# A change to a kernel

A Trainium2 kernel in Tile for eight cores. Each change is traced through the code before it is run; then its result is given, and at the end why.

## The inputs

From the reference program:

~~~python
D_MODEL = 1024
BATCH = 1
SEQ = 512
DEPTH = 2
GRID_W = 64
ROPE_THETA = 10000.0
Q_BLOCK = 128
EPS = 1e-6
N_MIXERS = 2
N_MEM = 256
MEM_HEADS = 4
MEM_HEAD_DIM = 128
MEM_W = MEM_HEADS * MEM_HEAD_DIM
MLA_HEADS = 8
MLA_Q_RANK = 384
MLA_KV_RANK = 256
MLA_NOPE = 128
MLA_ROPE = 64
MLA_V = 128
MLA_IN_W = MLA_Q_RANK + MLA_KV_RANK + MLA_ROPE
GQA_HEADS = 8
GQA_KV_HEADS = 2
GQA_HEAD_DIM = 128
GQA_Q_W = GQA_HEADS * GQA_HEAD_DIM
GQA_KV_W = GQA_KV_HEADS * GQA_HEAD_DIM
GQA_IN_W = GQA_Q_W + 2 * GQA_KV_W
MIX_W = MLA_HEADS * MLA_V + MEM_W
D_FF = -(-8 * D_MODEL // (3 * 256)) * 256
kernel_name = "hybrid_mla_gqa_memory_encoder"
_drawn_inputs = setup_float32
def setup_float32(seed: int = 0) -> dict:
    key = jax.random.key(0)
    ks = iter(jax.random.split(key, 32))
    n_mla = (DEPTH + 1) // 2
    n_gqa = DEPTH // 2
    def w(shape, fan_in):
        return jax.random.normal(next(ks), shape, jnp.float32) * (fan_in ** -0.5)
    def gain(shape):
        return 1.0 + 0.05 * jax.random.normal(next(ks), shape, jnp.float32)
    return {
        "x": jax.random.normal(next(ks), (BATCH, SEQ, D_MODEL), jnp.float32),
        "mem": jax.random.normal(next(ks), (BATCH, N_MEM, D_MODEL), jnp.float32),
        "mem_norm": gain((D_MODEL,)),
        "norm_mix": gain((DEPTH, D_MODEL)),
        "norm_ffn": gain((DEPTH, D_MODEL)),
        "w_out": w((DEPTH, MIX_W, D_MODEL), MIX_W),
        "w_mem_kv": w((DEPTH, D_MODEL, 2 * MEM_W), D_MODEL),
        "memq_norm": gain((DEPTH, MEM_HEAD_DIM)),
        "memk_norm": gain((DEPTH, MEM_HEAD_DIM)),
        "w_gate_up": w((DEPTH, D_MODEL, 2 * D_FF), D_MODEL),
        "w_down": w((DEPTH, D_FF, D_MODEL), D_FF),
        "mla_w_in": w((n_mla, D_MODEL, MLA_IN_W + MEM_W), D_MODEL),
        "mla_q_a_norm": gain((n_mla, MLA_Q_RANK)),
        "mla_w_q_b": w((n_mla, MLA_Q_RANK, MLA_HEADS * (MLA_NOPE + MLA_ROPE)), MLA_Q_RANK),
        "mla_kv_a_norm": gain((n_mla, MLA_KV_RANK)),
        "mla_w_kv_b": w((n_mla, MLA_KV_RANK, MLA_HEADS * (MLA_NOPE + MLA_V)), MLA_KV_RANK),
        "mla_q_norm": gain((n_mla, MLA_NOPE + MLA_ROPE)),
        "mla_k_norm": gain((n_mla, MLA_NOPE + MLA_ROPE)),
        "gqa_w_in": w((n_gqa, D_MODEL, GQA_IN_W + MEM_W), D_MODEL),
        "gqa_q_norm": gain((n_gqa, GQA_HEAD_DIM)),
        "gqa_k_norm": gain((n_gqa, GQA_HEAD_DIM)),
    }
def setup_float32(seed=0):
    import zlib
    import numpy as np
    out = dict(_drawn_inputs(seed))
    spreads = {}
    factors = {'mem_norm': 8.0,
     'norm_mix': 5.588,
     'memq_norm': 8.0,
     'memk_norm': 8.0,
     'mla_q_a_norm': 8.0,
     'mla_kv_a_norm': 8.0,
     'mla_q_norm': 8.0,
     'mla_k_norm': 8.0,
     'gqa_q_norm': 8.0,
     'gqa_k_norm': 8.0}
    for name, (base, spread) in spreads.items():
        noise = np.random.default_rng([zlib.crc32(name.encode()), seed]).standard_normal(out[name].shape)
        drawn = base * np.exp(spread * noise) if base else spread * noise
        out[name] = __import__('jax').numpy.asarray(drawn.astype(out[name].dtype))
    for name, factor in factors.items():
        out[name] = (out[name] * factor).astype(out[name].dtype)
    return out
def setup_inputs():
    return {k: jnp.asarray(v).astype(jnp.bfloat16) for k, v in setup_float32(0).items()}
~~~

## The kernel

This version passes the check below. Parts that the changes do not touch are left out, as marked.

~~~python
import numpy as np
import concourse.bass as bass
from concourse import mybir
from concourse.masks import make_identity
ALL = ("core_a", "core_b", "hbm")
F32 = mybir.dt.float32
F32R = mybir.dt.float32r
F16 = mybir.dt.float16
BF = mybir.dt.bfloat16
I32 = mybir.dt.int32
A = mybir.AluOpType
ACT = mybir.ActivationFunctionType
X = mybir.AxisListType.X
ET = mybir.EngineType
GROUPS = [list(range(8))]
EPS = 1e-6
def input_shard_spec():
    return {
        "x": (None, ALL, None),
        "mla_w_q_b": (None, None, ALL),
        "mla_w_kv_b": (None, None, ALL),
        "w_down": (None, ALL, None),
    }
SHARE = {}
for _tag, _names in {
    "A": "allcq allp0 allp1", "B": "mhl allsa", "Bh": "mg32 allh0 allh1", "C": "kq part0 part1 allsb", "E": "wm0 tab1",
    "F": "memt wm1", "G": "allkv acts0 payk acts1", "H": "sqk sqk1", "I": "sqq allkv1", "J": "xg0 qpt sqq1",
    "K": "allmq allr0 allr1", "N": "xT0 x2_0 x2_1", "O": "x1_0 x1_1", "sqx": "sqx0 sqx1 sq1", "xh": "xh0 xh1 xg1",
    "cat": "cat0 cat1", "rf": "rf0 rf1", "r2": "rd0 rd1", "vf": "vf0 vf1", "ao": "ao0 ao1", "xo": "xo tg fina",
    "xhl": "xhl finb", "tc_": "sqc t1_1", "tm": "tm_a paymq payq1", "tq": "tq t1_0", "allk": "allk allq1", "vt": "vt0 vt1",
    "q1": "t2_0 t2_1", "cg32": "cg32 k1", "x3b": "sqkm x3b",
}.items():
    for _n in _names.split():
        SHARE[_n] = _tag
def _rope_tables(dim):
    pos = np.arange(512)
    row, col = (pos // 64).astype(np.float32), (pos % 64).astype(np.float32)
    ad = dim // 2
    inv = np.float32(10000.0) ** (-np.arange(0, ad, 2, dtype=np.float32) / np.float32(ad))
    ar, ac = row[:, None] * inv, col[:, None] * inv
    c = np.concatenate([np.cos(ar), np.cos(ar), np.cos(ac), np.cos(ac)], 1)
    s = np.concatenate([-np.sin(ar), np.sin(ar), -np.sin(ac), np.sin(ac)], 1)
    return c.T.astype(np.float32), s.T.astype(np.float32)
def _partner(d, w):
    return d ^ w
def kernel(tc, ins, outs):
    nc = tc.nc
    V, S, P, T = nc.vector, nc.scalar, nc.gpsimd, nc.tensor
    pid = nc.sync.partition_id()
    cm, sm = _rope_tables(64)
    cg, sg = _rope_tables(128)
    d_mla = nc.inline_tensor(np.concatenate([cm, sm], 0), name="rope_mla")
    d_gqa = nc.inline_tensor(np.concatenate([cg, sg], 1).astype(np.float16), name="rope_gqa")
    perm = np.zeros((128, 256), np.float16)
# ... lines 55 to 60 left out
    with tc.sbuf_pool(name="w", bufs=1) as wp, tc.sbuf_pool(name="a", bufs=1) as ap, \
         tc.sbuf_pool(name="r", bufs=2) as rp, tc.psum_pool(name="ps", bufs=8) as pp, \
         tc.manual_schedule(engines={ET.PE, ET.Activation, ET.DVE, ET.SP}):
        def psum(dt=F32):
            n = 512 if dt == F32 else 1024
            return pp.tile([128, n], dt, name="ps", tag="ps")
        def sb(shape, dt, name):
            return ap.tile(shape, dt, name=name, tag=SHARE.get(name, name))
        def bc(ap2, n):
            return ap2.unsqueeze(2).to_broadcast([ap2.shape[0], ap2.shape[1], n])
        def mid(ap2, n):
            return ap2.unsqueeze(1).to_broadcast([ap2.shape[0], n, ap2.shape[1]])
        dma = nc.sync.dma_start
        xo = sb([128, 1024], BF, "xo")
        dma(out=xo[0:64, :], in_=ins["x"][0])
        G0 = sb([16, 128], BF, "G0")
        S.dma_start(out=G0[:], in_=ins["norm_mix"].rearrange("l (k p) -> (l k) p", p=128))
        junk = sb([128, 1024], BF, "junk")
        P.memset(junk[:], 0.0)
        G1 = sb([8, 128], BF, "G1")
        G2 = sb([32, 128], BF, "G2")
        V.memset(G1[:], 0.0)
        gcol = {("mix", 0): 40, ("mix", 1): 48}
        fill = {0: 0, 1: 0}
        def grow(eng, g, names, ap_, n, w=128):
            o = fill[g]
            eng(out=(G1, G2)[g][o:o + n, 0:w], in_=ap_)
            fill[g] += n
            for name, c in names:
                gcol[name] = o + c + (32 if g == 0 else 0)
        win0 = wp.tile([128, 8, 1280], BF, name="win0", tag="W2")
        src = ins["mla_w_in"][0].rearrange("(k p) n -> p k n", p=128)
        dma(out=win0[:, :, 0:320], in_=src[:, :, 384:704])
        grow(dma, 0, [("kva", 0)], ins["mla_kv_a_norm"][0].rearrange("(k p) -> k p", p=128), 2)
        grow(S.dma_start, 0, [("qa", 0)], ins["mla_q_a_norm"][0].rearrange("(k p) -> k p", p=128), 3)
        grow(S.dma_start, 0, [("qpe", 0)], ins["mla_q_norm"][:, 128:192], 1, 64)
        grow(S.dma_start, 0, [("kpe", 0)], ins["mla_k_norm"][:, 128:192], 1, 64)
        warm = sb([1, 2], F32, "warm")
        V.memset(warm[:], 0.0)
        S.activation(out=warm[:], in_=warm[:], func=ACT.Exp)
        dma(out=win0[:, :, 384:768], in_=src[:, :, 0:384])
        perms = sb([128, 2, 128], F16, "perms")
        dma(out=perms[:], in_=d_perm[:, :].rearrange("p (a n) -> p a n", a=2))
        tm_o = sb([128, 64], F32, "tm_o")
        dma(out=tm_o[:], in_=d_mla[:, bass.ds(pid * 64, 64)])
        wkv = wp.tile([128, 2, 256], BF, name="wkv")
        dma(out=wkv[:], in_=ins["mla_w_kv_b"][0].rearrange("(k p) n -> p k n", p=128))
        wq = wp.tile([128, 3, 256], BF, name="wq")
        dma(out=wq[:, :, 0:192], in_=ins["mla_w_q_b"][0].rearrange("(k p) n -> p k n", p=128))
        memt = sb([128, 2, 1024], BF, "memt")
        dma(out=memt[:], in_=ins["mem"][0].rearrange("(t p) n -> p t n", p=128))
        grow(dma, 1, [("mem", 0)], ins["mem_norm"].rearrange("(k p) -> k p", p=128), 8)
        grow(dma, 1, [(("ffn", 0), 0), (("ffn", 1), 8)], ins["norm_ffn"].rearrange("l (k p) -> (l k) p", p=128), 16)
        grow(dma, 1, [("memq", 0)], ins["memq_norm"][:, :], 2)
        grow(dma, 1, [("memk", 0)], ins["memk_norm"][:, :], 2)
        grow(dma, 1, [("qn", 0)], ins["mla_q_norm"][:, 0:128], 1)
        grow(dma, 1, [("kn", 0)], ins["mla_k_norm"][:, 0:128], 1)
        grow(dma, 1, [("gq", 0)], ins["gqa_q_norm"][:, :], 1)
        grow(dma, 1, [("gk", 0)], ins["gqa_k_norm"][:, :], 1)
        hm = sb([128, 2], F32, "hm")
        dma(out=hm[:], in_=d_mask[bass.ds(pid, 1), :, :].rearrange("a p o -> (a p) o"))
        tm_a = sb([128, 512], F32, "tm_a")
        dma(out=tm_a[:], in_=d_mla[:, :])
        wm = [sb([128, 8, 2, 128], BF, "wm0"), None]
        mcol = (pid % 4) * 128
        def load_wm(l):
            for i in range(2):
                dma(out=wm[l][:, :, i, :],
                    in_=ins["w_mem_kv"][l].rearrange("(k p) n -> p k n", p=128)[:, :, bass.ds(mcol + i * 512, 128)])
        id32 = sb([128, 128], F32, "id32")
        make_identity(nc, id32[:])
        idb = sb([128, 128], BF, "idb")
        V.tensor_copy(out=idb[:], in_=id32[:])
        idh = sb([128, 128], F16, "idh")
        V.tensor_copy(out=idh[:], in_=id32[:])
        onesb = sb([128, 128], BF, "onesb")
        V.memset(onesb[:], 1.0)
        onesr = sb([128, 128], F32R, "onesr")
        V.tensor_copy(out=onesr[:], in_=onesb[:])
        Mdup = sb([128, 128], F32, "Mdup")
        for a in range(2):
            for b in range(2):
                V.tensor_copy(out=Mdup[a * 64:a * 64 + 64, b * 64:b * 64 + 64], in_=id32[a * 64:a * 64 + 64, a * 64:a * 64 + 64])
        gains = sb([128, 56], F32, "gains")
        def gc(name, n):
            return gains[:, gcol[name]:gcol[name] + n]
        def rsqrt_steps(out, v):
            shp = list(v.shape)
            ti = rp.tile(shp, I32, name="rs_i")
            V.tensor_scalar(out=ti[:], in0=v.bitcast(I32), scalar1=1, scalar2=None, op0=A.logical_shift_right)
            yield
            V.tensor_scalar(out=out.bitcast(I32), in0=ti[:], scalar1=-1, scalar2=0x5F3759DF, op0=A.mult, op1=A.add)
            yield
            t = rp.tile(shp, F32, name="rs_t")
            for _ in range(2):
                V.tensor_mul(out=t[:], in0=out, in1=out)
                yield
                V.scalar_tensor_tensor(out=t[:], in0=t[:], scalar=-0.5, in1=v, op0=A.mult, op1=A.mult)
                yield
                V.scalar_tensor_tensor(out=out, in0=t[:], scalar=1.5, in1=out, op0=A.add, op1=A.mult)
                yield
        def rsqrt(out, v, *between):
            todo = list(between)
            for _ in rsqrt_steps(out, v):
                if todo:
                    todo.pop(0)()
            for f in todo:
                f()
        def warmers(n):
            ps = psum()
            for _ in range(n):
                T.matmul(ps[:], lhsT=junk[:, 0:128], rhs=junk[:, 0:512], start=True, stop=True)
        def collective(n, *dsts):
            return tc.collective(replica_groups=GROUPS, shared_outs=list(dsts), sems=n)
        def send(cc, i, dst, src_, pattern, kind="repeat"):
            inc = cc.remote_dma_broadcast_einops(dst, src_, remote_sem=cc.sems[i], **{kind: pattern})
            cc.wait_inc(cc.sems[i], inc, acquire=[dst])
        def gate(dst, src_):
            dma(out=dst, in_=src_)
        mhl = sb([128, 8, 256], F16, "mhl")
        ssm = sb([128, 2], F32, "ssm")
        mps = []
        def mem_t(mt):
            ps = psum(BF)
            for k in range(8):
                T.transpose(ps[:, k * 128:(k + 1) * 128], memt[:, mt, k * 128:(k + 1) * 128], idb[:])
            mps.append(ps)
        def mem_in(mt, h):
            V.tensor_mul(out=mhl[:, h * 4:h * 4 + 4, mt * 128:mt * 128 + 128], in0=mps[mt][:, h * 512:h * 512 + 512].rearrange("p (k t) -> p k t", k=4),
                         in1=bc(gc("mem", 8)[:, h * 4:h * 4 + 4], 128))
        def mem_ms(mt):
            S.activation(out=junk[:], in_=memt[:, mt, :], func=ACT.Square, accum_out=ssm[:, mt:mt + 1])
        def mem_k(l, ps):
            for k in range(8):
                T.matmul(ps[:, 0:256], lhsT=wm[l][:, k, 0, :], rhs=mhl[:, k, :], start=(k == 0), stop=(k == 7))
        def mem_v(l, ps):
            for mt in range(2):
                for k in range(8):
                    T.matmul(ps[:, 256 + mt * 128:384 + mt * 128], lhsT=mhl[:, k, mt * 128:mt * 128 + 128], rhs=wm[l][:, k, 1, :],
                             start=(k == 0), stop=(k == 7))
        def mem_k_stats(l, ps, misc):
            sqkm = sb([128, 256], F32R, "sqkm")
            S.activation(out=sqkm[:], in_=ps[:, 0:256], func=ACT.Square)
            for mt in range(2):
                T.matmul(misc[:, 256 + mt * 2:258 + mt * 2], lhsT=sqkm[:, mt * 128:mt * 128 + 128], rhs=onesr[:, 0:2], start=True, stop=True)
        def mem_k_chain(m, l, ps, misc, kdt):
# ... lines 207 to 216 left out
            hl = rp.tile([128, 2, 2], BF, name="sprd2")
# ... lines 218 to 222 left out
            rks = rp.tile([128, 256], F32, name="rks", bufs=1)
            S.copy(out=rks[:], in_=rkm)
            yield
            km = m["k"] = sb([128, 256], kdt, f"km{l}")
            V.scalar_tensor_tensor(out=km[:], in0=ps[:, 0:256], scalar=gmem[:, l:l + 1], in1=rks[:], op0=A.mult, op1=A.mult)
        def mem_vs(l, ps, rs):
            vm = sb([128, 2, 128], F16, f"vm{l}")
            for mt in range(2):
                S.mul(out=vm[:, mt], in_=ps[:, 256 + mt * 128:384 + mt * 128], mul=rs[:, 2 + mt:3 + mt])
            return vm
        def spread_mm(hl, n, ps):
            for t in range(n):
                for i in range(2):
                    T.matmul(ps[:, t * 128:(t + 1) * 128], lhsT=hl[:, i, t:t + 1].to_broadcast([128, 128]), rhs=idb[:],
                             start=(i == 0), stop=(i == 1))
            return ps[:, 0:n * 128]
        def spread(cols, n):
            hl = rp.tile([128, 2, n], BF, name=f"sprd{n}")
            V.tensor_copy(out=hl[:, 0], in_=cols)
            V.tensor_sub(out=hl[:, 1], in0=cols, in1=hl[:, 0])
            return spread_mm(hl, n, psum())
        def mem_s(m):
            m["s"] = psum()
            for b in range(2):
                T.matmul(m["s"][:, b * 256:(b + 1) * 256], lhsT=m["q"][:, b * 128:(b + 1) * 128], rhs=m["k"][:], start=True, stop=True)
        def mem_mx(m):
            ps3 = m["s"][:].rearrange("p (b w) -> p b w", b=2)
            mx = m["mx"] = rp.tile([128, 2], F32, name="mxm")
            V.reduce_max(out=mx[:], in_=ps3, axis=X)
            V.tensor_mul(out=mx[:], in0=mx[:], in1=m["sc"][:, 1])
        def mem_ex(m):
            m["sm"] = rp.tile([128, 2], F32, name="smm")
            pe = m["pe"] = rp.tile([128, 512], F16, name="pe")
            for b in range(2):
                S.activation(out=pe[:, b * 256:(b + 1) * 256], in_=m["s"][:, b * 256:(b + 1) * 256], func=ACT.Exp,
                             bias=m["mx"][:, b:b + 1], scale=m["sc"][:, 0, b:b + 1], accum_out=m["sm"][:, b:b + 1])
        def mem_nm(m):
            pe = m["pe"]
            rc = rp.tile([128, 2], F32, name="rcm")
            V.reciprocal(out=rc[:], in_=m["sm"][:])
            pr = rp.tile([128, 512], F16, name="pr")
            for b in range(2):
                V.tensor_scalar(out=pr[:, b * 256:(b + 1) * 256], in0=pe[:, b * 256:(b + 1) * 256], scalar1=rc[:, b:b + 1], scalar2=None, op0=A.mult)
            tp = m["tp"] = psum(F16)
            for j in range(4):
                T.transpose(tp[:, j * 128:(j + 1) * 128], pr[:, j * 128:(j + 1) * 128], idh[:])
        def mem_pc(m):
            pt = m["pt"] = rp.tile([128, 4, 128], F16, name="pt")
            V.tensor_copy(out=pt[:].rearrange("p a b -> p (a b)"), in_=m["tp"][:, 0:512])
        def mem_va(m, ao):
            po = psum()
            for b in range(2):
                for mt in range(2):
                    T.matmul(po[:, b * 128:(b + 1) * 128], lhsT=m["v"][:, mt, :], rhs=m["pt"][:, b * 2 + mt, :], start=(mt == 0), stop=(mt == 1))
            po4 = po[:, 0:256].rearrange("p (s t) -> p s t", s=4)
            S.mul(out=ao[:, 0:4, 1, :], in_=po4, mul=hm[:, 0:1])
            V.tensor_scalar(out=ao[:, 4:8, 1, :], in0=po4, scalar1=hm[:, 1:2], scalar2=None, op0=A.mult)
        warmers(4)
        g0 = psum(BF)
        T.transpose(g0[:, 0:16], G0[:], idb[0:16, 0:16])
        xps = psum(BF)
        for k in range(8):
            T.transpose(xps[:, k * 64:(k + 1) * 64], xo[0:64, k * 128:(k + 1) * 128], idb[0:64, 0:64])
        warmers(3)
        V.tensor_copy(out=gains[:, 40:56], in_=g0[:, 0:16])
        xps3 = xps[:, 0:512].rearrange("p (k t) -> p k t", k=8)
        xg = sb([128, 8, 64], F32, "xg0")
        xhl = sb([128, 2, 8, 64], BF, "xhl")
        for h in (slice(0, 4), slice(4, 8)):
            V.tensor_mul(out=xg[:, h], in0=xps3[:, h], in1=bc(gc(("mix", 0), 8)[:, h], 64))
            S.copy(out=xhl[:, 0, h], in_=xg[:, h])
        for h in (slice(0, 4), slice(4, 8)):
            V.tensor_sub(out=xhl[:, 1, h], in0=xg[:, h], in1=xhl[:, 0, h])
        sqx0 = sb([128, 8, 2, 64], BF, "sqx0")
        for i in range(2):
            S.activation(out=sqx0[:, :, i], in_=xps3, func=ACT.Square)
        xT = sb([128, 8, 64], F32, "xT0")
        for i in range(2):
            S.copy(out=win0[:, :, 320:384].rearrange("p k (b i w) -> p k b i w", b=2, i=2)[:, :, :, i],
                          in_=win0[:, :, 256:320].rearrange("p k (b i w) -> p k b i w", b=2, i=2)[:, :, :, 1 - i])
        def proj0(ps, blk, col):
            for hl in range(2):
                for k in range(8):
                    T.matmul(ps[:, blk * 64:(blk + 1) * 64], lhsT=win0[:, k, col:col + 128], rhs=xhl[:, hl, k, :],
                             start=(k == 0 and hl == 0), stop=(k == 7 and hl == 1))
        sqc = sb([128, 5, 2, 64], F32R, "sqc")
        paykv = sb([128, 2, 64], F16, "paykv")
        payq = sb([128, 3, 64], F16, "payq")
        pay2 = sb([128, 70], F32, "pay2")
        allkv = sb([128, 2, 8, 64], F16, "allkv")
        allcq = sb([128, 3, 8, 64], F16, "allcq")
        allk = sb([128, 8, 70], F32, "allk")
        allmq = sb([128, 8, 64], F32, "allmq")
        cc_ = collective(4, allkv[:], allcq[:], allk[:], allmq[:])
        cc = cc_.__enter__()
        if True:
            pkv = psum()
            for b in range(2):
                proj0(pkv, b, b * 128)
            pkv3 = pkv[:, 0:128].rearrange("p (b t) -> p b t", b=2)
            g1 = psum(BF)
            T.transpose(g1[:, 0:8], G1[:], idb[0:8, 0:8])
            V.tensor_copy(out=gains[:, 32:40], in_=g1[:, 0:8])
            V.tensor_mul(out=paykv[:], in0=pkv3, in1=bc(gc("kva", 2), 64))
            send(cc, 0, allkv[:], paykv[:], "R p j t -> S p j R t")
            for i in range(2):
                S.activation(out=sqc[:, 0:2, i], in_=pkv3, func=ACT.Square)
            gsw_i = sb([128, 4], BF, "gsw_i")
            gsw = sb([128, 4], F32, "gsw")
            def swap_gains(o, name, i):
                gps = psum()
                V.tensor_copy(out=gsw_i[:, o:o + 2], in_=gc(name, 2))
                T.matmul(gps[:, 0:2], lhsT=perms[:, i, :], rhs=gsw_i[:, o:o + 2], start=True, stop=True)
                V.tensor_copy(out=gsw[:, o:o + 2], in_=gps[:, 0:2])
            pk = psum()
            proj0(pk, 0, 256)
            sqp = sb([128, 64], F32R, "sqp")
            S.activation(out=sqp[:], in_=pk[:, 0:64], func=ACT.Square)
            st = psum()
            for k in range(8):
# ... lines 343 to 345 left out
            for j in range(2):
                T.matmul(st[:, 128:130], lhsT=sqc[:, j].rearrange("p a t -> p (a t)"), rhs=onesr[:, 0:2], start=(j == 0), stop=(j == 1))
            swap_gains(0, "qpe", 1)
            T.matmul(st[:, 64:128], lhsT=onesr[:], rhs=sqp[:], start=True, stop=True)
            kt = sb([128, 64], F32, "kt")
            V.scalar_tensor_tensor(out=kt[:], in0=pk[:, 0:64], scalar=gsw[:, 1:2], in1=tm_o[:], op0=A.mult, op1=A.mult)
            pq = psum()
            proj0(pq, 0, 384)
            T.matmul(pk[:, 64:128], lhsT=Mdup[:], rhs=kt[:], start=True, stop=True)
            for b in range(1, 3):
                proj0(pq, b, 384 + b * 128)
            pq3 = pq[:, 0:192].rearrange("p (b t) -> p b t", b=3)
            e2b = sb([128, 64], F32, "e2b")
            V.tensor_scalar(out=e2b[:], in0=st[:, 0:64], scalar1=EPS / 1024, scalar2=EPS * EPS, op0=A.mult, op1=A.add)
            e2 = sb([128, 1], F32, "e2")
            V.tensor_scalar(out=e2[:], in0=st[:, 132:133], scalar1=EPS / 1024, scalar2=EPS * EPS, op0=A.mult, op1=A.add)
            v65 = sb([128, 66], F32, "v65")
            V.scalar_tensor_tensor(out=v65[:, 0:64], in0=st[:, 64:128], scalar=1.0 / 128, in1=e2b[:], op0=A.mult, op1=A.add)
            V.tensor_scalar(out=v65[:, 64:65], in0=st[:, 128:129], scalar1=1.0 / 256, scalar2=e2[:], op0=A.mult, op1=A.add)
            r65 = sb([128, 65], F32, "r65")
            chain = rsqrt_steps(r65[:], v65[:, 0:65])
            for _ in range(4):
                next(chain, None)
            V.tensor_mul(out=payq[:], in0=pq3, in1=bc(gc("qa", 3), 64))
            send(cc, 1, allcq[:], payq[:], "R p j t -> S p j R t")
            for i in range(2):
                S.activation(out=sqc[:, 2:5, i], in_=pq3, func=ACT.Square)
            for j in range(3):
                T.matmul(st[:, 130:132], lhsT=sqc[:, 2 + j].rearrange("p a t -> p (a t)"), rhs=onesr[:, 0:2], start=(j == 0), stop=(j == 2))
            for _ in chain:
                pass
            V.tensor_mul(out=pay2[:, 0:64], in0=pk[:, 64:128], in1=r65[:, 0:64])
            V.tensor_scalar(out=pay2[:, 66:67], in0=v65[:, 64:65], scalar1=EPS, scalar2=None, op0=A.mult)
            V.tensor_copy(out=pay2[:, 67:68], in_=r65[:, 64:65])
            V.tensor_copy(out=pay2[:, 68:70], in_=e2[:].to_broadcast([128, 2]))
            V.tensor_scalar(out=v65[:, 65:66], in0=st[:, 130:131], scalar1=1.0 / 384, scalar2=e2[:], op0=A.mult, op1=A.add)
            V.tensor_scalar(out=pay2[:, 64:66], in0=v65[:, 65:66].to_broadcast([128, 2]), scalar1=EPS, scalar2=None, op0=A.mult)
            send(cc, 2, allk[:], pay2[:], "R p f -> S p R f")
        gate(win0[0:1, 0, 768:769], payq[0:1, 0, 0:1].bitcast(BF))
        dma(out=win0[:, :, 768:1280], in_=src[:, :, 704:1216])
        gate(wm[0][0:1, 0, 0:2, 0], pay2[0:1, 0:2].bitcast(BF)[:, 1::2])
        load_wm(0)
        tg = sb([128, 2, 512], F16, "tg")
        wout = {}
        def load_wout(l, src_):
            wo = wp.tile([128, 12, 1024], BF, name=f"wout{l}", tag="W1")
            so = ins["w_out"][l].rearrange("(k p) n -> p k n", p=128)
            for k in (0, 4, 8):
                gate(wo[0:1, k, 0:1], kT[0:1, 0:1].bitcast(BF)[:, 1::2] if l == 0 and k == 0 else src_[:, 0:1])
                dma(out=wo[:, k:k + 4, :], in_=so[:, k:k + 4, :])
                if l == 0 and k == 0:
                    yield
            wout[l] = wo
            yield
        def load_gu(l, src_):
            wg = wp.tile([128, 8, 2, 352], BF, name=f"wgu{l}")
            sg_ = ins["w_gate_up"][l].rearrange("(k p) n -> p k n", p=128)
            gate(wg[0:1, 0, 0:2, 0], src_[:, 0:2])
            for h in range(2):
                dma(out=wg[:, :, h, :], in_=sg_[:, :, bass.ds(pid * 352 + h * 2816, 352)])
            return wg
        def load_dn(l, src_):
            wd = wp.tile([128, 3, 1024], BF, name=f"wdn{l}")
            gate(wd[0:1, 0:3:2, 0], src_[:, 0:2])
            dma(out=wd[:, 0:2, :], in_=ins["w_down"][l, 0:256].rearrange("(k p) n -> p k n", p=128))
            dma(out=wd[0:96, 2, :], in_=ins["w_down"][l, 256:352])
            return wd
        g2 = psum(BF)
        T.transpose(g2[:, 0:32], G2[:], idb[0:32, 0:32])
        V.tensor_copy(out=gains[:, 0:32], in_=g2[:, 0:32])
        swap_gains(2, "gq", 0)
        gnope = sb([128, 1], F32, "gnope")
        V.tensor_mul(out=gnope[:], in0=gc("qn", 1), in1=gc("kn", 1))
        for i in range(2):
            S.copy(out=wq[:, :, 192:256].rearrange("p k (b i w) -> p k b i w", b=2, i=2)[:, :, :, i],
                   in_=wq[:, :, 128:192].rearrange("p k (b i w) -> p k b i w", b=2, i=2)[:, :, :, 1 - i])
        S.copy(out=xT[:], in_=xps3)
        gmem = sb([128, 2], F32, "gmem")
        V.tensor_mul(out=gmem[:], in0=gc("memq", 2), in1=gc("memk", 2))
        tq = sb([128, 512], F32, "tq")
        S.mul(out=tq[:], in_=tm_a[:], mul=gsw[:, 0:1])
        def wide(ps, w, nj, c, src_):
            for j in range(nj):
                T.matmul(ps[:], lhsT=w[:, j, c:c + 128], rhs=src_[:, j], start=(j == 0), stop=(j == nj - 1))
        def stats(ps, srcs):
            n = len(srcs)
            for t in range(4):
                for i, s_ in enumerate(srcs):
                    o = (t * n + i) * 2
                    T.matmul(ps[:, o:o + 2], lhsT=s_[:, t * 128:(t + 1) * 128], rhs=onesr[:, 0:2], start=True, stop=True)
            return ps[:, 0:8 * n].rearrange("p (t i two) -> p t i two", t=4, i=n)[:, :, :, 0]
        def scales(r, n, name, d):
            sc = sb([128, 2, n], F32, name)
            for i, sgn in enumerate((1.0, -1.0)):
                V.tensor_scalar(out=sc[:, i], in0=r, scalar1=sgn * d ** -0.5, scalar2=None, op0=A.mult)
            return sc
        def mem_q_proj0():
            pm = mem0["pm"] = psum()
            for b in range(4):
                proj0(pm, b, 768 + b * 128)
        def mem_q_send0():
            paymq = sb([128, 8, 64], F32, "paymq")
            pm4 = mem0["pm"][:, 0:256].rearrange("p (h t) -> p h t", h=4)
            S.mul(out=paymq[:, 0:4], in_=pm4, mul=hm[:, 0:1])
            V.tensor_scalar(out=paymq[:, 4:8], in0=pm4, scalar1=hm[:, 1:2], scalar2=None, op0=A.mult)
            send(cc, 3, allmq[:], paymq[:], "R p S t -> S p R t", "rearrange")
            cc_.__exit__(None, None, None)
        mem0 = {}
        for t in range(2):
            mem_t(t)
        for t in range(2):
            for h in range(2):
                mem_in(t, h)
        pkn, pvv, pqn, pqp = psum(), psum(), psum(), psum()
        wide(pkn, wkv, 2, 0, allkv)
        sqk = sb([128, 512], F32R, "sqk")
        S.activation(out=sqk[:], in_=pkn[:], func=ACT.Square)
        for t in range(4):
            for j in range(2):
                T.matmul(pvv[:, t * 128:(t + 1) * 128], lhsT=allkv[:, j, 2 * t:2 * t + 2].rearrange("p r t -> p (r t)"),
                         rhs=wkv[:, j, 128:256], start=(j == 0), stop=(j == 1))
        wide(pqn, wq, 3, 0, allcq)
        sqq = sb([128, 2, 512], F32R, "sqq")
        S.activation(out=sqq[:, 0], in_=pqn[:], func=ACT.Square)
        wide(pqp, wq, 3, 128, allcq)
        S.activation(out=sqq[:, 1], in_=pqp[:], func=ACT.Square)
        qpt = sb([128, 512], F32, "qpt")
        V.tensor_mul(out=qpt[:], in0=pqp[:], in1=tq[:])
        kq = sb([128, 4, 512], F32R, "kq")
        kT, qT, qpT, kpT = (kq[:, i, :] for i in range(4))
        S.copy(out=qT, in_=pqn[:])
        est = sb([128, 4, 6], F32, "est")
        for h in range(2):
            V.tensor_copy(out=est[h * 64:h * 64 + 64], in_=allk[h * 64:h * 64 + 64, h::2, 64:70])
        V.tensor_copy(out=kpT.rearrange("p (r t) -> p r t", r=8), in_=allk[:, :, 0:64])
        sps = stats(psum(), [sqq[:, 0], sqq[:, 1], sqk[:]])
        kg = rp.tile([128, 512], F32, name="gn")
        S.mul(out=kg[:], in_=pkn[:], mul=gnope[:])
        vt0 = sb([128, 4, 128], F16, "vt0")
        for t in range(4):
            S.mul(out=vt0[:, t, :], in_=pvv[:, t * 128:(t + 1) * 128], mul=est[:, t, 3:4])
        for t in range(2):
            mem_ms(t)
        vst = sb([128, 4, 3], F32, "vst")
        V.scalar_tensor_tensor(out=vst[:], in0=sps, scalar=1.0 / 128, in1=est[:, :, 0:3], op0=A.mult, op1=A.add)
        r3 = sb([128, 4, 3], F32, "r3")
        rsqrt(r3[:].rearrange("p a b -> p (a b)"), vst[:].rearrange("p a b -> p (a b)"))
        rr = sb([128, 8], F32, "rr")
        V.tensor_copy(out=rr[:, 0:4], in_=r3[:, :, 2])
        V.tensor_mul(out=rr[:, 4:8], in0=r3[:, :, 0], in1=r3[:, :, 1])
        rkp = spread(rr[:, 0:4], 4)
        V.tensor_mul(out=rr[:, 4:8], in0=rr[:, 4:8], in1=vst[:, :, 0])
        mem_q_proj0()
        rhp = spread(rr[:, 4:8], 4)
        V.tensor_mul(out=kT, in0=kg[:], in1=rkp)
        for t in range(4):
            V.tensor_mul(out=qpT[:, t * 128:(t + 1) * 128], in0=qpt[:, t * 128:(t + 1) * 128], in1=rhp[:, t * 128:(t + 1) * 128])
            if t == 0:
                scq = scales(r3[:, :, 0], 4, "scq", 192)
        mem_q_send0()
        wl = load_wout(0, allmq[0:1, 0, :].bitcast(BF)[:, 1::2])
        next(wl)
        def mem_q_v(v, ps2, e_ap):
            V.tensor_scalar(out=v, in0=e_ap[:, 0:2], scalar1=hm[:, 0:1], scalar2=None, op0=A.mult)
            V.scalar_tensor_tensor(out=v, in0=e_ap[:, 2:4], scalar=hm[:, 1:2], in1=v, op0=A.mult, op1=A.add)
            yield
            V.scalar_tensor_tensor(out=v, in0=ps2, scalar=1.0 / 128, in1=v, op0=A.mult, op1=A.add)
            yield
        def mem_q0():
            mem0["q"] = sb([128, 256], F32R, "qm0")
            V.tensor_add(out=mem0["q"][:].rearrange("p (r t) -> p r t", r=4), in0=allmq[:, 0:4], in1=allmq[:, 4:8])
            sqm = sb([128, 256], F32R, "sqm")
            S.activation(out=sqm[:], in_=mem0["q"][:], func=ACT.Square)
            for b in range(2):
                T.matmul(mem0["m"][:, 320 + b * 2:322 + b * 2], lhsT=sqm[:, b * 128:(b + 1) * 128], rhs=onesr[:, 0:2], start=True, stop=True)
        def mem_q0_chain():
            v = sb([128, 2], F32, "vmq")
            yield from mem_q_v(v[:], mem0["m"][:, 320:324].rearrange("p (b two) -> p b two", two=2)[:, :, 0], est[:, :, 4])
            r = sb([128, 2], F32, "rmq")
            yield from rsqrt_steps(r[:], v[:])
            mem0["sc"] = scales(r[:], 2, "scm0", 128)
        def mem_k0():
            mem0["ps"] = psum()
            mem_k(0, mem0["ps"])
            mem0["m"] = psum()
            mem_k_stats(0, mem0["ps"], mem0["m"])
        class Head:
            def __init__(self, l, scores, vt, sc):
                self.ao = sb([128, 8, 2, 64], F16, f"ao{l}")
                self.scores, self.vt, self.sc, self.po = scores, vt, sc, None
                self.ps, self.nb, self.pe, self.sm, self.tp, self.pt = ({} for _ in range(6))
            def s(self, t):
                self.ps[t] = psum()
                self.scores(t, self.ps[t])
            def mx(self, t):
                mx = rp.tile([128, 1], F32, name="mx", bufs=4)
                V.reduce_max(out=mx[:], in_=self.ps[t][:], axis=X)
                nb = self.nb[t] = rp.tile([128, 1], F32, name="nb", bufs=4)
                V.tensor_mul(out=nb[:], in0=mx[:], in1=self.sc[:, 1, t:t + 1])
            def ex(self, t):
                sm_ = self.sm[t] = rp.tile([128, 1], F32, name="sm", bufs=4)
                pe = self.pe[t] = rp.tile([128, 512], F16, name="pe")
                S.activation(out=pe[:], in_=self.ps[t][:], func=ACT.Exp, bias=self.nb[t][:], scale=self.sc[:, 0, t:t + 1], accum_out=sm_[:])
            def nm(self, t):
                rc = rp.tile([128, 1], F32, name="rc", bufs=4)
                V.reciprocal(out=rc[:], in_=self.sm[t][:])
                pr = rp.tile([128, 512], F16, name="pr")
                V.tensor_scalar(out=pr[:], in0=self.pe[t][:], scalar1=rc[:], scalar2=None, op0=A.mult)
                tp = self.tp[t] = psum(F16)
                for j in range(4):
                    T.transpose(tp[:, j * 128:(j + 1) * 128], pr[:, j * 128:(j + 1) * 128], idh[:])
            def pc(self, t, eng):
                pt = self.pt[t] = rp.tile([128, 4, 128], F16, name="pt")
                eng(out=pt[:].rearrange("p a b -> p (a b)"), in_=self.tp[t][:, 0:512])
            def va(self, t):
                if self.po is None:
                    self.po = psum()
                for j in range(4):
                    T.matmul(self.po[:, t * 128:(t + 1) * 128], lhsT=self.vt[:, j, :], rhs=self.pt[t][:, j, :], start=(j == 0), stop=(j == 3))
            def out(self, h):
                eng = (S.copy, V.tensor_copy)[h]
                eng(out=self.ao[:, h * 4:h * 4 + 4, 0], in_=self.po[:, h * 256:h * 256 + 256].rearrange("p (s t) -> p s t", s=4))
        def step(g, n=1):
            for _ in range(n):
                next(g, None)
        def scores0(t, ps):
            T.matmul(ps[:], lhsT=qpT[:, t * 128:(t + 1) * 128], rhs=kpT, start=True, stop=False)
            T.matmul(ps[:], lhsT=qT[:, t * 128:(t + 1) * 128], rhs=kT, start=False, stop=True)
        def post(l, ao, xT, wo, wgu, wdn, finish, after_r, after_p):
# ... lines 575 to 584 left out
            with collective(4, cat[:], allh[:], allr[:]) as cc:
# ... lines 586 to 589 left out
                for c in range(2):
# ... lines 591 to 595 left out
                    V.tensor_add(out=x1[:, sl], in0=xT[:, sl], in1=po[c][:, 0:256].rearrange("p (k t) -> p k t", k=4))
                    V.tensor_mul(out=xh[:, sl], in0=x1[:, sl], in1=bc(gc(g, 8)[:, sl], 64))
                    send(cc, 1 + c, allh[:, c].rearrange("p r k t -> p r (k t)"), xh[:, sl].rearrange("p k t -> p (k t)"), "R p f -> S p R f")
                    S.activation(out=sqx[:, sl], in_=x1[:, sl], func=ACT.Square)
                for k in range(8):
                    T.matmul(sp[:, 0:64], lhsT=onesb[:], rhs=sqx[:, k, :], start=(k == 0), stop=(k == 7))
# ... lines 602 to 609 left out
            for fs in ((0, 1), (2,)):
# ... lines 611 to 618 left out
                for f in fs:
                    m = 128 if f < 2 else 96
                    gn = rp.tile([128, 512], F32, name="gn")
                    V.tensor_mul(out=gn[0:m, :], in0=pgu[f, 0][0:m, :], in1=allr_[0:m, :])
                    th = rp.tile([128, 512], F32, name="th", bufs=1)
                    S.activation(out=th[0:m, :], in_=gn[0:m, :], func=ACT.Tanh, scale=0.5)
                    V.scalar_tensor_tensor(out=gn[0:m, :], in0=th[0:m, :], scalar=1.0, in1=gn[0:m, :], op0=A.add, op1=A.mult)
                    V.tensor_mul(out=acts[0:m, f, :], in0=gn[0:m, :], in1=pgu[f, 1][0:m, :])
# ... lines 627 to 629 left out
            with collective(2, allp[:]) as cc:
# ... lines 631 to 643 left out
                for c in range(2):
                    ps = psum()
                    for r_ in range(8):
                        T.matmul(ps[:, 0:256], lhsT=idb[:], rhs=allp[:, c, r_].rearrange("p f t -> p (f t)"), start=(r_ == 0), stop=(r_ == 7))
                    sl = slice(c * 4, c * 4 + 4)
                    tmp = rp.tile([128, 4, 64], F32, name="tmp", bufs=1)
# ... lines 650 to 669 left out
        hd.nm(2)
        kc = mem_k_chain(mem0, 0, mem0["ps"], mem0["m"], F32R)
        step(kc, 4)
        hd.pc(2, V.tensor_copy)
# ... lines 674 to 676 left out
        hd.va(2)
        mem_v(0, mem0["ps"])
        step(kc, 2)
        mem_q0()
# ... lines 681 to 688 left out
        step(qc, 20)
        mem0["v"] = mem_vs(0, mem0["ps"], mem0["r"])
        hd.out(0)
        hd.out(1)
        mem_s(mem0)
        mem_mx(mem0)
        mem_ex(mem0)
        mem_nm(mem0)
        mem_pc(mem0)
        ao0 = hd.ao
        mem_va(mem0, ao0)
        next(wl)
        wo0 = wout[0]
# ... lines 702 to 707 left out
        def finish0(c, sl, x1, tmp, x2):
            V.tensor_add(out=x2[:, sl], in0=x1[:, sl], in1=tmp[:])
            V.tensor_mul(out=xg1[:, sl], in0=x2[:, sl], in1=bc(gc(("mix", 1), 8)[:, sl], 64))
            for i in range(2):
                S.activation(out=sq1[:, sl, i], in_=x2[:, sl], func=ACT.Square)
            if c == 0:
                hold["w"] = [psum(), psum(), psum()]
# ... lines 715 to 720 left out
        win1 = wp.tile([128, 8, 2048], BF, name="win1", tag="W2")
        s1 = ins["gqa_w_in"][0].rearrange("(k p) n -> p k n", p=128)
        def load_late(allr):
            gate(win1[0:1, 0:8:2, 0], allr[:, 0:4])
            for k in range(0, 8, 2):
                dma(out=win1[:, k:k + 2, :], in_=s1[:, k:k + 2, :])
            gate(tg[0:1, 0, 0:1], allr[:, 0:1].bitcast(F16))
            dma(out=tg[:], in_=d_gqa[:, :].rearrange("p (a n) -> p a n", a=2))
        tab1 = sb([128, 4, 512], F16, "tab1")
        def load_wm1(a_):
            wm[1] = sb([128, 8, 2, 128], BF, "wm1")
            gate(wm[1][0:1, 0, 0:2, 0], a_[:, 0:2])
            load_wm(1)
            for i, (j, col) in enumerate(((0, gc("gq", 1)), (1, gsw[:, 2:3]), (0, gc("gk", 1)), (1, gsw[:, 3:4]))):
                S.mul(out=tab1[:, i], in_=tg[:, j], mul=col)
        x2 = post(0, ao0, xT, wo0, gu0, dn0, finish0, load_late, load_wm1)
# ... lines 737 to 775 left out
        sqq1 = sb([128, 512], F32R, "sqq1")
        S.activation(out=sqk1[:], in_=kraw, func=ACT.Square)
        S.activation(out=sqq1[:], in_=qraw, func=ACT.Square)
        pps = [psum(), psum()]
        T.matmul(pps[0][:], lhsT=perms[:, 0, :], rhs=kraw, start=True, stop=True)
# ... lines 781 to 786 left out
        def rope1(i, n):
            raw = (kraw, qraw)[i]
            if n == 0:
                V.tensor_mul(out=t1[i][:], in0=raw, in1=tab1[:, 2 - 2 * i])
            elif n == 1:
                V.tensor_mul(out=t2[i][:], in0=pps[i][:], in1=tab1[:, 3 - 2 * i])
            else:
                V.tensor_add(out=t1[i][:], in0=t1[i][:], in1=t2[i][:])
# ... lines 795 to 798 left out
        V.tensor_add(out=mem1["q"][:].rearrange("p (r t) -> p r t", r=4), in0=allq1[:, 1, 0:4], in1=allq1[:, 1, 4:8])
        sqm1 = sb([128, 256], F32R, "sqm")
        S.activation(out=sqm1[:], in_=mem1["q"][:], func=ACT.Square)
        for h in range(2):
            V.tensor_copy(out=est1[h * 64:h * 64 + 64], in_=alls1[h * 64:h * 64 + 64, h::2, :])
# ... lines 804 to 810 left out
        V.scalar_tensor_tensor(out=vst1, in0=s4, scalar=1.0 / 128, in1=est1[:, :, 0:1].to_broadcast([128, 4, 2]), op0=A.mult, op1=A.add)
# ... lines 812 to 819 left out
        V.tensor_mul(out=k1[:], in0=t1[0][:], in1=rk1)
# ... lines 821 to 823 left out
        def scores1(t, ps):
            T.matmul(ps[:], lhsT=t1[1][:, t * 128:(t + 1) * 128], rhs=k1[:], start=True, stop=True)
# ... lines 826 to 859 left out
        def finish1(c, sl, x1, tmp, x2):
            V.tensor_add(out=x3b[:, sl], in0=x1[:, sl], in1=tmp[:])
        post(1, ao1, x2, wo1, gu1, dn1, finish1, lambda a_: None, lambda a_: None)
        alls = [sb([64, 8, 512], BF, f"alls{c}") for c in "ab"]
        with collective(2, alls[0][:], alls[1][:]) as cc:
            for c in range(2):
                fin = sb([64, 512], BF, f"fin{'ab'[c]}")
                ps = psum(BF)
                for k in range(4):
                    T.transpose(ps[0:64, k * 128:(k + 1) * 128], x3b[:, c * 4 + k, :], idb[:])
                V.tensor_copy(out=fin[:], in_=ps[0:64, 0:512])
                send(cc, c, alls[c][:], fin[:], "R p f -> S p R f")
                dma(out=outs[0][0, :, c * 512:(c + 1) * 512].rearrange("(r t) n -> t r n", t=64), in_=alls[c][:])
~~~

## The check

Each version is built for the chip and then run in the instruction-level simulator with its race detector on. The run must end, and the outputs must be finite and agree with the reference within bounds. A version can fail by a data race, a semaphore race, a deadlock, NaN or inf, wrong values, a read of memory that it has not written, or a refusal by the build. The simulator fills memory that was never written with NaN and refuses most reads of bytes that still belong to an earlier tile. Tile gives a tile its slot at its first write; tiles of one tag take their slots in the order in which the code first writes them, while other ready work may be reordered; a deadlock over slots is found when the kernel is built.

## Change 1, to the kernel above

~~~diff
--- before.py
+++ after.py
@@ -75,12 +75,15 @@
         dma(out=xo[0:64, :], in_=ins["x"][0])
         G0 = sb([16, 128], BF, "G0")
         S.dma_start(out=G0[:], in_=ins["norm_mix"].rearrange("l (k p) -> (l k) p", p=128))
+        warm = sb([1, 2], F32, "warm")
+        V.memset(warm[:], 0.0)
+        S.activation(out=warm[:], in_=warm[:], func=ACT.Exp)
         junk = sb([128, 1024], BF, "junk")
-        P.memset(junk[:], 0.0)
-        G1 = sb([8, 128], BF, "G1")
+        V.memset(junk[:, 0:512], 0.0)
+        G1 = sb([16, 128], BF, "G1")
         G2 = sb([32, 128], BF, "G2")
         V.memset(G1[:], 0.0)
-        gcol = {("mix", 0): 40, ("mix", 1): 48}
+        gcol = {("mix", 0): 48, ("mix", 1): 56}
         fill = {0: 0, 1: 0}
         def grow(eng, g, names, ap_, n, w=128):
             o = fill[g]
@@ -95,9 +98,7 @@
         grow(S.dma_start, 0, [("qa", 0)], ins["mla_q_a_norm"][0].rearrange("(k p) -> k p", p=128), 3)
         grow(S.dma_start, 0, [("qpe", 0)], ins["mla_q_norm"][:, 128:192], 1, 64)
         grow(S.dma_start, 0, [("kpe", 0)], ins["mla_k_norm"][:, 128:192], 1, 64)
-        warm = sb([1, 2], F32, "warm")
-        V.memset(warm[:], 0.0)
-        S.activation(out=warm[:], in_=warm[:], func=ACT.Exp)
+        grow(S.dma_start, 0, [("mem", 0)], ins["mem_norm"].rearrange("(k p) -> k p", p=128), 8)
         dma(out=win0[:, :, 384:768], in_=src[:, :, 0:384])
         perms = sb([128, 2, 128], F16, "perms")
         dma(out=perms[:], in_=d_perm[:, :].rearrange("p (a n) -> p a n", a=2))
@@ -109,7 +110,8 @@
         dma(out=wq[:, :, 0:192], in_=ins["mla_w_q_b"][0].rearrange("(k p) n -> p k n", p=128))
         memt = sb([128, 2, 1024], BF, "memt")
         dma(out=memt[:], in_=ins["mem"][0].rearrange("(t p) n -> p t n", p=128))
-        grow(dma, 1, [("mem", 0)], ins["mem_norm"].rearrange("(k p) -> k p", p=128), 8)
+        tm_a = sb([128, 512], F32, "tm_a")
+        dma(out=tm_a[:], in_=d_mla[:, :])
         grow(dma, 1, [(("ffn", 0), 0), (("ffn", 1), 8)], ins["norm_ffn"].rearrange("l (k p) -> (l k) p", p=128), 16)
         grow(dma, 1, [("memq", 0)], ins["memq_norm"][:, :], 2)
         grow(dma, 1, [("memk", 0)], ins["memk_norm"][:, :], 2)
@@ -119,8 +121,6 @@
         grow(dma, 1, [("gk", 0)], ins["gqa_k_norm"][:, :], 1)
         hm = sb([128, 2], F32, "hm")
         dma(out=hm[:], in_=d_mask[bass.ds(pid, 1), :, :].rearrange("a p o -> (a p) o"))
-        tm_a = sb([128, 512], F32, "tm_a")
-        dma(out=tm_a[:], in_=d_mla[:, :])
         wm = [sb([128, 8, 2, 128], BF, "wm0"), None]
         mcol = (pid % 4) * 128
         def load_wm(l):
@@ -141,7 +141,7 @@
         for a in range(2):
             for b in range(2):
                 V.tensor_copy(out=Mdup[a * 64:a * 64 + 64, b * 64:b * 64 + 64], in_=id32[a * 64:a * 64 + 64, a * 64:a * 64 + 64])
-        gains = sb([128, 56], F32, "gains")
+        gains = sb([128, 64], F32, "gains")
         def gc(name, n):
             return gains[:, gcol[name]:gcol[name] + n]
         def rsqrt_steps(out, v):
@@ -284,7 +284,7 @@
         for k in range(8):
             T.transpose(xps[:, k * 64:(k + 1) * 64], xo[0:64, k * 128:(k + 1) * 128], idb[0:64, 0:64])
         warmers(3)
-        V.tensor_copy(out=gains[:, 40:56], in_=g0[:, 0:16])
+        V.tensor_copy(out=gains[:, 48:64], in_=g0[:, 0:16])
         xps3 = xps[:, 0:512].rearrange("p (k t) -> p k t", k=8)
         xg = sb([128, 8, 64], F32, "xg0")
         xhl = sb([128, 2, 8, 64], BF, "xhl")
@@ -300,6 +300,9 @@
         for i in range(2):
             S.copy(out=win0[:, :, 320:384].rearrange("p k (b i w) -> p k b i w", b=2, i=2)[:, :, :, i],
                           in_=win0[:, :, 256:320].rearrange("p k (b i w) -> p k b i w", b=2, i=2)[:, :, :, 1 - i])
+        def wide(ps, w, nj, c, src_):
+            for j in range(nj):
+                T.matmul(ps[:], lhsT=w[:, j, c:c + 128], rhs=src_[:, j], start=(j == 0), stop=(j == nj - 1))
         def proj0(ps, blk, col):
             for hl in range(2):
                 for k in range(8):
@@ -321,8 +324,8 @@
                 proj0(pkv, b, b * 128)
             pkv3 = pkv[:, 0:128].rearrange("p (b t) -> p b t", b=2)
             g1 = psum(BF)
-            T.transpose(g1[:, 0:8], G1[:], idb[0:8, 0:8])
-            V.tensor_copy(out=gains[:, 32:40], in_=g1[:, 0:8])
+            T.transpose(g1[:, 0:16], G1[:], idb[0:16, 0:16])
+            V.tensor_copy(out=gains[:, 32:48], in_=g1[:, 0:16])
             V.tensor_mul(out=paykv[:], in0=pkv3, in1=bc(gc("kva", 2), 64))
             send(cc, 0, allkv[:], paykv[:], "R p j t -> S p j R t")
             for i in range(2):
@@ -370,6 +373,10 @@
             send(cc, 1, allcq[:], payq[:], "R p j t -> S p j R t")
             for i in range(2):
                 S.activation(out=sqc[:, 2:5, i], in_=pq3, func=ACT.Square)
+            for t in range(2):
+                mem_t(t)
+            pkn = psum()
+            wide(pkn, wkv, 2, 0, allkv)
             for j in range(3):
                 T.matmul(st[:, 130:132], lhsT=sqc[:, 2 + j].rearrange("p a t -> p (a t)"), rhs=onesr[:, 0:2], start=(j == 0), stop=(j == 2))
             for _ in chain:
@@ -381,7 +388,7 @@
             V.tensor_scalar(out=v65[:, 65:66], in0=st[:, 130:131], scalar1=1.0 / 384, scalar2=e2[:], op0=A.mult, op1=A.add)
             V.tensor_scalar(out=pay2[:, 64:66], in0=v65[:, 65:66].to_broadcast([128, 2]), scalar1=EPS, scalar2=None, op0=A.mult)
             send(cc, 2, allk[:], pay2[:], "R p f -> S p R f")
-        gate(win0[0:1, 0, 768:769], payq[0:1, 0, 0:1].bitcast(BF))
+        gate(win0[0:1, 0, 768:769], e2[0:1, 0:1].bitcast(BF)[:, 1:2])
         dma(out=win0[:, :, 768:1280], in_=src[:, :, 704:1216])
         gate(wm[0][0:1, 0, 0:2, 0], pay2[0:1, 0:2].bitcast(BF)[:, 1::2])
         load_wm(0)
@@ -410,23 +417,12 @@
             dma(out=wd[:, 0:2, :], in_=ins["w_down"][l, 0:256].rearrange("(k p) n -> p k n", p=128))
             dma(out=wd[0:96, 2, :], in_=ins["w_down"][l, 256:352])
             return wd
-        g2 = psum(BF)
-        T.transpose(g2[:, 0:32], G2[:], idb[0:32, 0:32])
-        V.tensor_copy(out=gains[:, 0:32], in_=g2[:, 0:32])
-        swap_gains(2, "gq", 0)
-        gnope = sb([128, 1], F32, "gnope")
-        V.tensor_mul(out=gnope[:], in0=gc("qn", 1), in1=gc("kn", 1))
         for i in range(2):
             S.copy(out=wq[:, :, 192:256].rearrange("p k (b i w) -> p k b i w", b=2, i=2)[:, :, :, i],
                    in_=wq[:, :, 128:192].rearrange("p k (b i w) -> p k b i w", b=2, i=2)[:, :, :, 1 - i])
         S.copy(out=xT[:], in_=xps3)
-        gmem = sb([128, 2], F32, "gmem")
-        V.tensor_mul(out=gmem[:], in0=gc("memq", 2), in1=gc("memk", 2))
         tq = sb([128, 512], F32, "tq")
         S.mul(out=tq[:], in_=tm_a[:], mul=gsw[:, 0:1])
-        def wide(ps, w, nj, c, src_):
-            for j in range(nj):
-                T.matmul(ps[:], lhsT=w[:, j, c:c + 128], rhs=src_[:, j], start=(j == 0), stop=(j == nj - 1))
         def stats(ps, srcs):
             n = len(srcs)
             for t in range(4):
@@ -439,10 +435,11 @@
             for i, sgn in enumerate((1.0, -1.0)):
                 V.tensor_scalar(out=sc[:, i], in0=r, scalar1=sgn * d ** -0.5, scalar2=None, op0=A.mult)
             return sc
-        def mem_q_proj0():
-            pm = mem0["pm"] = psum()
-            for b in range(4):
-                proj0(pm, b, 768 + b * 128)
+        def mem_q_proj0(bs):
+            if "pm" not in mem0:
+                mem0["pm"] = psum()
+            for b in bs:
+                proj0(mem0["pm"], b, 768 + b * 128)
         def mem_q_send0():
             paymq = sb([128, 8, 64], F32, "paymq")
             pm4 = mem0["pm"][:, 0:256].rearrange("p (h t) -> p h t", h=4)
@@ -451,22 +448,23 @@
             send(cc, 3, allmq[:], paymq[:], "R p S t -> S p R t", "rearrange")
             cc_.__exit__(None, None, None)
         mem0 = {}
-        for t in range(2):
-            mem_t(t)
+        pqn, pqp, pvv = psum(), psum(), psum()
+        sqk = sb([128, 512], F32R, "sqk")
+        S.activation(out=sqk[:], in_=pkn[:], func=ACT.Square)
+        wide(pqn, wq, 3, 0, allcq)
+        sqq = sb([128, 2, 512], F32R, "sqq")
+        S.activation(out=sqq[:, 0], in_=pqn[:], func=ACT.Square)
+        g2 = psum(BF)
+        T.transpose(g2[:, 0:32], G2[:], idb[0:32, 0:32])
+        V.tensor_copy(out=gains[:, 0:32], in_=g2[:, 0:32])
+        swap_gains(2, "gq", 0)
+        gnope = sb([128, 1], F32, "gnope")
+        V.tensor_mul(out=gnope[:], in0=gc("qn", 1), in1=gc("kn", 1))
+        gmem = sb([128, 2], F32, "gmem")
+        V.tensor_mul(out=gmem[:], in0=gc("memq", 2), in1=gc("memk", 2))
         for t in range(2):
             for h in range(2):
                 mem_in(t, h)
-        pkn, pvv, pqn, pqp = psum(), psum(), psum(), psum()
-        wide(pkn, wkv, 2, 0, allkv)
-        sqk = sb([128, 512], F32R, "sqk")
-        S.activation(out=sqk[:], in_=pkn[:], func=ACT.Square)
-        for t in range(4):
-            for j in range(2):
-                T.matmul(pvv[:, t * 128:(t + 1) * 128], lhsT=allkv[:, j, 2 * t:2 * t + 2].rearrange("p r t -> p (r t)"),
-                         rhs=wkv[:, j, 128:256], start=(j == 0), stop=(j == 1))
-        wide(pqn, wq, 3, 0, allcq)
-        sqq = sb([128, 2, 512], F32R, "sqq")
-        S.activation(out=sqq[:, 0], in_=pqn[:], func=ACT.Square)
         wide(pqp, wq, 3, 128, allcq)
         S.activation(out=sqq[:, 1], in_=pqp[:], func=ACT.Square)
         qpt = sb([128, 512], F32, "qpt")
@@ -479,6 +477,10 @@
             V.tensor_copy(out=est[h * 64:h * 64 + 64], in_=allk[h * 64:h * 64 + 64, h::2, 64:70])
         V.tensor_copy(out=kpT.rearrange("p (r t) -> p r t", r=8), in_=allk[:, :, 0:64])
         sps = stats(psum(), [sqq[:, 0], sqq[:, 1], sqk[:]])
+        for t in range(4):
+            for j in range(2):
+                T.matmul(pvv[:, t * 128:(t + 1) * 128], lhsT=allkv[:, j, 2 * t:2 * t + 2].rearrange("p r t -> p (r t)"),
+                         rhs=wkv[:, j, 128:256], start=(j == 0), stop=(j == 1))
         kg = rp.tile([128, 512], F32, name="gn")
         S.mul(out=kg[:], in_=pkn[:], mul=gnope[:])
         vt0 = sb([128, 4, 128], F16, "vt0")
@@ -493,10 +495,11 @@
         rr = sb([128, 8], F32, "rr")
         V.tensor_copy(out=rr[:, 0:4], in_=r3[:, :, 2])
         V.tensor_mul(out=rr[:, 4:8], in0=r3[:, :, 0], in1=r3[:, :, 1])
+        mem_q_proj0(range(2))
         rkp = spread(rr[:, 0:4], 4)
         V.tensor_mul(out=rr[:, 4:8], in0=rr[:, 4:8], in1=vst[:, :, 0])
-        mem_q_proj0()
         rhp = spread(rr[:, 4:8], 4)
+        mem_q_proj0(range(2, 4))
         V.tensor_mul(out=kT, in0=kg[:], in1=rkp)
         for t in range(4):
             V.tensor_mul(out=qpT[:, t * 128:(t + 1) * 128], in0=qpt[:, t * 128:(t + 1) * 128], in1=rhp[:, t * 128:(t + 1) * 128])
~~~

### Trace

1. The hunks in order.
 - `warm` and its Exp move up; `junk` is now zeroed by `V.memset(junk[:, 0:512], 0.0)`; `G1` grows to 16 rows; the mix columns become 48 and 56.
 - The old `warm` place is replaced by a grow of `mem` into group 0 (`G1`).
 - The grow of `mem` into group 1 (`G2`) goes away; the `tm_a` load moves up.
 - `gains` becomes 64 columns wide, and the g0 copy goes to 48:64.
 - `wide` is defined earlier.
 - The g1 transpose and its copy now cover 16 columns, to gains 32:48.
 - `mem_t` twice and `wide(pkn, wkv, 2, 0, allkv)` move in front of the last `st` statistic.
 - The win0 gate source becomes `e2`.
 - g2, `swap_gains(2, ...)`, `gnope` and `gmem` move behind the `pqn` square.
 - `mem_q_proj0` takes block lists and is called in two halves; the `pvv` matmuls move behind the stats.

2. `junk`: do the readers stay inside 0:512? `warmers` reads `junk[:, 0:128]` and `junk[:, 0:512]`. `mem_ms` uses `out=junk[:]`, a write. The printed reads lie in the zeroed half, and the memset moves from GpSimd to VectorE, into SBUF, which that engine may write. The `warm` memset still precedes its Exp.

3. `G1` rows: `fill[0]` runs 0, then kva 2, qa 5, qpe 6, kpe 7, mem 15. The columns are kva 32, qa 34, qpe 37, kpe 38 and mem 39..46. Row 15 and the right halves of the two 64-wide rows come from `V.memset(G1[:], 0.0)`, which covers all 16 rows before the DMAs, an overlap that Tile orders. `gains[:, 32:48]` holds them, and mix at 48..63 fits `gains` [128, 64]. The slice `gc("mem", 8)` is 39:47, written by the g1 copy before `mem_in`. This group is complete.

4. `G2` rows: does losing the `mem` rows leave a hole? The remaining grows into group 1 are ffn 16 (two layers of 8), memq 2, memk 2, qn 1, kn 1, gq 1 and gk 1. `fill[1]` runs 16, 18, 20, 21, 22, 23, 24. Before the change, the 8 mem rows made exactly 32, so every row of `G2 = sb([32, 128], BF, "G2")` was written by a DMA. Now rows 24..31 get no DMA.

5. Who else could write rows 24..31? The memset is `V.memset(G1[:], 0.0)` and names `G1` only; no printed line clears `G2`. `G2` is not in `SHARE`, so it has its own tag in pool `a` with bufs=1, and no earlier tile under that tag left data there. The left-out lines 55 to 60 come before `G2` exists. Lines 343 to 345 stand among the `st` matmuls, and nothing printed suggests a write of `G2` there.

6. Who reads rows 24..31? `T.transpose(g2[:, 0:32], G2[:], idb[0:32, 0:32])` takes all 32 rows, unchanged by the move. So TensorE reads 8 x 128 bf16 elements that nothing has written; the simulator holds NaN there. `V.tensor_copy(out=gains[:, 0:32], in_=g2[:, 0:32])` then reads the resulting columns 24..31.

7. Would it be harmless, as no name points at columns 24..31? The named columns end at gk 23, and `gc("gq", 2)` is 22:24, so later arithmetic does not use 24..31. The Trainium skill's tensor engine page gives the transpose as a matmul of the data with an identity, `out = in.T @ identity`. If the zeros of the identity multiply the NaN rows, all 32 columns become NaN; if values pass straight through, columns 24..31 are still NaN. In either case the operand read itself touches unwritten bytes. It does not depend on the schedule.

8. Does anything stop the build or hang sooner? PSUM first: by first write the tiles are warmers, g0, xps, warmers, pkv, g1, pk, st, gps, pq, mps0, mps1, pkn. When pkn is first written, at most xps, pk, st, pq, mps0, mps1 and pkn need to be live: 7 of 8. If slots rotate, mps0 is tile 10 and takes slot 2 after xps, waiting for `S.copy(out=xT[:], in_=xps3)`. ScalarE's work before that copy is the squares of pq and the two wq copies, none of which needs `mem_t`. No cycle closes.

9. Continuing the rotation: pkn follows pkv, pqn follows g1, g2 follows pk, the next gps follows st, pqp follows the old gps, stats follow pq, pvv follows mps0, pm follows mps1, rkp follows pkn and rhp follows pqn. The last readers of pk and st are the `pay2` and `v65` instructions, in front on VectorE. mps0 and mps1 end at `mem_in`, which precedes pvv and pm. pkn ends at `S.mul(out=kg[:], ...)`, in front of the spread. Each predecessor is released by earlier work.

10. `wide(pkn, wkv, 2, 0, allkv)` now stalls TensorE until all peers' first payload lands, before the last `st` statistic and so before send 2. Can cores wait on one another? Send 0 needs `paykv`, built from `pkv` and the g1 gains before this wait, and `cc.wait_inc(cc.sems[0], inc, acquire=[dst])` is already recorded. Each core sends before it waits, so no ring forms.

11. The gate: `e2[0:1, 0:1].bitcast(BF)[:, 1:2]` is one bf16 element, the high half of `e2`, going to one element of `win0`. `e2` is written earlier by a tensor_scalar, and the load of 768:1280 overlaps the gated byte range, so it comes after. Sizes and dtypes match.

12. The moved consumers: `gnope` is written before `kg`, `gmem` before `mem_k_chain`, and `gsw[:, 2:4]` before `tab1`. `mem_q_proj0(range(2))` and then `range(2, 4)` write columns 0:256 of one `pm`, both before `mem_q_send0`; the spreads between them use other PSUM tiles. `tm_a` is still first in its tag, ahead of `paymq`. The body of `mem_k_chain` is partly left out and decides nothing here.

13. Weighing: slots, collectives and moved reads close. The one certain fault is the 32-row transpose of a `G2` that now has 24 written rows. It is met early, before any attention output, on every schedule. The forecast is a failure by reading never-written memory, with NaN as its possible visible form.

Verdict before the run: it reads memory that it has not written, or goes out of bounds (chance of passing: 4 in 100).

### Result

The version produced NaN or inf.

~~~text
concourse.bass_interp.WorkerFailure: Worker process crashed during simulation: 1 (exit code 1), 3 (exit code 1), 4 (exit code 1), 5 (exit code 1), 6 (exit code 1), 7 (exit code 1), 8 (exit code 1)
Worker 1 raised bass_rust.NonfiniteError: ps_433 has 1024 nan elements, 25%
(The other workers' errors are in this exception's `raised`, and on stderr.)
~~~

## Trying a fix

Steps 4 to 6 found this fault: `G2` has 24 written rows, and `T.transpose(g2[:, 0:32], G2[:], ...)` reads 32. The 8 unwritten rows times 128 give the 1024 nan elements, 25% of that output's 4096. The read must end at row 24, since no name uses columns 24 to 31.

~~~diff
--- before.py
+++ after.py
@@ -82,5 +82,5 @@
         V.memset(junk[:, 0:512], 0.0)
         G1 = sb([16, 128], BF, "G1")
-        G2 = sb([32, 128], BF, "G2")
+        G2 = sb([24, 128], BF, "G2")
         V.memset(G1[:], 0.0)
         gcol = {("mix", 0): 48, ("mix", 1): 56}
@@ -456,6 +456,6 @@
         S.activation(out=sqq[:, 0], in_=pqn[:], func=ACT.Square)
         g2 = psum(BF)
-        T.transpose(g2[:, 0:32], G2[:], idb[0:32, 0:32])
-        V.tensor_copy(out=gains[:, 0:32], in_=g2[:, 0:32])
+        T.transpose(g2[:, 0:24], G2[:], idb[0:24, 0:24])
+        V.tensor_copy(out=gains[:, 0:24], in_=g2[:, 0:24])
         swap_gains(2, "gq", 0)
         gnope = sb([128, 1], F32, "gnope")
~~~

All 24 rows of `G2` are written by the six grows, so the transpose and its copy see only written data. Columns 24 to 31 of `gains` stay unwritten; the printed readers go through `gc`, whose group 1 names end at column 23. A left-out line that reads them by number is unlikely. The moved `mem_t` and `pkn` work, which the NaN may have hidden behind it, closes by the trace, so a pass is likely. Chance of passing: 85 in 100.

The patched version passed the check.

The pass confirms that nothing else in change 1 fails this check once 24 rows are transposed; the patched version was not run on a chip. The patch cures the fault for the check, adds no order and gives up no part of the change. The forecast's "the six grows" is wrong: seven group 1 grows fill the 24 rows. Its "must end at row 24" is too strong: by the code, a `V.memset` of all 32 rows of `G2` before its DMAs, as `G1` has, would also leave no unwritten row (not run). No run tested the three changed lines apart. Its view of left-out lines as unlikely readers of columns 24 to 31 was a guess.

## Why change 1 failed

The rule comes from the check's text: memory that was never written holds NaN in the simulator, and a transpose of the whole tile reads each of its rows, whether or not a name points at the resulting column. Before the change, the 8 `mem` rows filled `G2` to its declared 32 rows, so it needed no memset such as the one that `G1` has. On the printed lines no `gc` slice reads columns 24 to 31.

On a chip. In the simulator the NaN stays in columns 24 to 31, which no printed `gc` slice reads; whether unwritten rows that hold NaN or inf would stay apart on a chip is left open by the page's `out = in.T @ identity` (not run).

The trace in hindsight. The forecast was right about the failure and its cause, but the class that the verdict named, a read of unwritten memory, is not the one reported, which is NaN. Steps 4 to 6 decided it and hold. Step 7 left open whether "all 32 columns become NaN" or only 24..31; the count in the message settles it for the simulator as 8 columns. Step 13 named NaN as the "possible visible form", and that is the form that was reported. Step 5 rested partly on left-out lines, and the message agrees with it. Steps 8 to 12 closed slots, collectives and moved reads; the patched version leaves those lines as they are and passes, which fits them in the simulator.

To carry over. When a change moves rows out of a buffer packed by a running offset, recount the rows still written and compare them with the full extent that its whole-tile transpose and copy read, even if the spare columns are never used.
